# A change to a kernel

A Trainium2 kernel in raw Bass. Each change is traced through the code before it is run; then its result is given, and at the end why.

## The inputs

From the reference program:

~~~python
D_MODEL = 1024
BATCH = 1
SEQ = 512
DEPTH = 2
GRID_W = 64
CTX_LEN = 256
NORM_EPS = 1e-6
HEAD_DIM = D_MODEL // 16
GLA_HEADS = 4
GLA_DV = HEAD_DIM
GLA_DK = HEAD_DIM // 2
GLA_GATE_RANK = 16
GLA_TAU = 16.0
GLA_CHUNK = 64
NAT_HEADS = 4
NAT_DH = HEAD_DIM
NAT_WIN_R = 8
NAT_WIN_C = 16
DIFF_HEADS = 4
DIFF_DH = HEAD_DIM
Q_BLOCK = 128
ROPE_BASE = 10000.0
PEER_HEADS = 8
PEER_NKEYS = 128
PEER_EXPERTS = PEER_NKEYS * PEER_NKEYS
PEER_QDIM = 128
PEER_HALF = PEER_QDIM // 2
PEER_TOPK = 16
PEER_TOKEN_BLOCK = 128
GLA_WIDTH = GLA_HEADS * GLA_DV
NAT_WIDTH = NAT_HEADS * NAT_DH
DIFF_WIDTH = DIFF_HEADS * 2 * DIFF_DH
MIX_WIDTH = GLA_WIDTH + NAT_WIDTH + DIFF_WIDTH
PROJ_SIZES = (GLA_HEADS * GLA_DK, GLA_HEADS * GLA_DK, GLA_WIDTH, GLA_WIDTH, GLA_GATE_RANK, GLA_GATE_RANK,
              NAT_WIDTH, NAT_WIDTH, NAT_WIDTH, DIFF_WIDTH, DIFF_WIDTH, DIFF_WIDTH)
PROJ_WIDTH = sum(PROJ_SIZES)
kernel_name = "hybrid_gla_natten_diffattn_peer_dit"
def setup_inputs(seed: int = 0) -> dict:
    key = jax.random.key(seed)
    ks = jax.random.split(key, 21)
    D = D_MODEL
    def nrm(k, shape, s):
        return jax.random.normal(k, shape, jnp.float32) * s
    return {
        "x": nrm(ks[0], (BATCH, SEQ, D), 1.0),
        "c": nrm(ks[1], (BATCH, D), 1.0),
        "ctx": nrm(ks[2], (BATCH, CTX_LEN, D), 1.0),
        "c_ctx": nrm(ks[3], (D,), 1.0),
        "ada_w": nrm(ks[4], (DEPTH, D, 6 * D), 0.5 * D ** -0.5),
        "ada_b": nrm(ks[5], (DEPTH, 6 * D), 0.01),
        "norm1_g": 1.0 + nrm(ks[6], (DEPTH, D), 0.02),
        "norm2_g": 1.0 + nrm(ks[7], (DEPTH, D), 0.02),
        "w_in": nrm(ks[8], (DEPTH, D, PROJ_WIDTH), D ** -0.5),
        "gla_gate_up": nrm(ks[9], (DEPTH, 2, GLA_GATE_RANK, GLA_HEADS * GLA_DK), GLA_GATE_RANK ** -0.5),
        "gla_gate_b": 1.0 + nrm(ks[10], (DEPTH, 2, GLA_HEADS * GLA_DK), 0.1),
        "gla_norm_g": 1.0 + nrm(ks[11], (DEPTH, GLA_WIDTH), 0.02),
        "nat_rpb": nrm(ks[12], (DEPTH, NAT_HEADS, 2 * NAT_WIN_R - 1, 2 * NAT_WIN_C - 1), 0.1),
        "diff_lambda": nrm(ks[13], (DEPTH, 4, DIFF_DH), 0.1),
        "diff_norm_g": 1.0 + nrm(ks[14], (DEPTH, DIFF_WIDTH), 0.02),
        "w_out": nrm(ks[15], (DEPTH, MIX_WIDTH, D), MIX_WIDTH ** -0.5),
        "peer_wq": nrm(ks[16], (DEPTH, D, PEER_HEADS * PEER_QDIM), D ** -0.5),
        "peer_subkeys": nrm(ks[17], (DEPTH, 2, PEER_NKEYS, PEER_HALF), PEER_HALF ** -0.5),
        "peer_u": nrm(ks[18], (DEPTH, PEER_EXPERTS, D), D ** -0.5),
        "peer_v": nrm(ks[19], (DEPTH, PEER_EXPERTS, D), PEER_HEADS ** -0.5),
        "final_g": 1.0 + nrm(ks[20], (D,), 0.02),
    }
def setup_inputs(seed=0):
    import zlib
    import numpy as np
    out = dict(_drawn_inputs(seed))
    spreads = {}
    factors = {'ada_b': 3.184,
     'norm1_g': 5.821,
     'norm2_g': 15.387,
     'gla_gate_b': 5.074,
     'gla_norm_g': 8.0,
     'nat_rpb': 8.0,
     'diff_lambda': 5.866,
     'diff_norm_g': 37.867,
     'final_g': 8.747}
    for name, (base, spread) in spreads.items():
        noise = np.random.default_rng([zlib.crc32(name.encode()), seed]).standard_normal(out[name].shape)
        drawn = base * np.exp(spread * noise) if base else spread * noise
        out[name] = jnp.asarray(drawn.astype(out[name].dtype))
    for name, factor in factors.items():
        out[name] = (out[name] * factor).astype(out[name].dtype)
    return out
~~~

## The kernel

This version passes the check below. Parts that the changes do not touch are left out, as marked.

~~~python
from contextlib import ExitStack
from math import exp as _exp
import numpy as np
import concourse.bass as bass
from concourse import mybir
ALU = mybir.AluOpType
ACT = mybir.ActivationFunctionType
F32 = mybir.dt.float32
U8 = mybir.dt.uint8
U32 = mybir.dt.uint32
AX_X = mybir.AxisListType.X
P = 128
D = 1024
KD = D // P
# ... lines 15 to 25 left out
HEADS = 4
# ... lines 27 to 29 left out
NLEV = len(LEVELS) + 1
TAU = 16.0
PH, TOPK, NKEYS = 8, 16, 128
SLOTS = PH * TOPK
EXPERTS = NKEYS * NKEYS
RING = 8
NEG = -3.0e38
# ... lines 37 to 42 left out
    for a, pos in enumerate((t // GRID_W, t % GRID_W)):
# ... lines 44 to 50 left out
        same = j // (2 * s) == i // (2 * s)
# ... lines 52 to 58 left out
    iota = np.broadcast_to(np.arange(16, dtype=np.float32), (P, 16))
# ... lines 60 to 63 left out
class Stage:
    def __init__(self, nc, name):
        self.nc, self.name, self.sems, self.gathers, self.stack = nc, name, [], [], ExitStack()
    def sem(self, name):
        s = self.stack.enter_context(self.nc.semaphore(f"{self.name}_{name}"))
        self.sems.append(s)
        return s
    def sb(self, name, shape, dt=F32):
        return self.stack.enter_context(self.nc.sbuf_tensor(f"{self.name}_{name}", shape, dt))
    def ps(self, name, shape):
        return self.stack.enter_context(self.nc.psum_tensor(f"{self.name}_{name}", shape, F32))
    def __enter__(self):
        return self
    def __exit__(self, *e):
        if e[0] is None:
            with self.nc.Block() as block:
                @block.sync
                def _(sp):
                    for s in self.sems:
                        sp.sem_clear(s)
                if self.gathers:
                    @block.gpsimd
                    def _(pool):
                        pool.dma_reset()
# ... lines 88 to 100 stand in the diff
    return bass.AP(ap.tensor, ap.offset, [[0, n]] + [list(x) for x in ap.ap][-1:])
class Model:
    pass
def setup(nc, m):
    NC, RINGW = 12, 4
    with Stage(nc, "setup") as st:
        w = st.sb("ada", [P, RINGW, KD, 512])
        cond = st.sb("cond", [2 * KD, P])
        silu_rows = st.sb("silurows", [2 * KD, P])
        rows = st.sb("rows", [2, NC * 512])
        pad = st.sb("pad", [DEPTH * HEADS * 15, P])
        acc = st.ps("acc", [P, 4, 512])
        tr = st.ps("tr", [P, 512])
        consts, conds, biases, rpb = st.sem("consts"), st.sem("conds"), st.sem("biases"), st.sem("rpb")
        ada = [st.sem(f"ada{i}") for i in range(RINGW)]
        silu_ready, used, added = st.sem("silu"), st.sem("used"), st.sem("added")
# ... lines 117 to 173 left out
def norm_modulate(nc, m, l, gain, which, t0, HT, st, block, ht, rows_of, H=None, after=None, squares=True):
# ... lines 175 to 178 left out
    tr = st.ps("htr", [P, 2, 2, 512])
    rows, ssq, mean, root, inv = (st.sem(x) for x in ("mod_rows", "ssq", "mean", "root", "inv"))
    coef, hs, hb, trs, shifts = (st.sem(x) for x in ("coef", "hscaled", "h", "htr", "shifts"))
    ev0, ev1 = ht
    tiles = list(range(t0, NT))
# ... lines 184 to 259 left out
        acc = st.ps("acc", [P, BANKS, 512])
# ... lines 261 to 314 left out
        def sb(name, shape, dt=F32):
            return ctx.enter_context(nc.sbuf_tensor(name, shape, dt))
        m.X = sb("X", [P, NT, D])
        m.silu = sb("silu", [P, 2, KD])
# ... lines 319 to 321 left out
        m.ident = m.small[:, 0:P]
        m.block = m.small[:, P:P + 256]
        m.window = m.small[:, P + 256:P + 256 + GRID_W]
        m.iota = m.small[:, P + 256 + GRID_W:SMALL]
        m.ug = [ctx.enter_context(nc.semaphore(f"u_rows{i}")) for i in range(RING)]
        m.vg = [ctx.enter_context(nc.semaphore(f"v_rows{i}")) for i in range(RING)]
# ... lines 328 to 354 left out
def bcast(ap, at, n):
    dims = [list(x) for x in ap.ap]
    return bass.AP(ap.tensor, ap.offset, dims[:at] + [[0, n]] + dims[at:])
def stretch(ap, n):
    dims = [list(x) for x in ap.ap]
    assert dims[-1][1] == 1
    return bass.AP(ap.tensor, ap.offset, dims[:-1] + [[0, n]])
# ... lines 362 to 364 left out
    orders = [[0, 1, 2, 3, 4, 5], [1, 0, 5, 4, 3, 2]]
    with ExitStack() as ctx:
        def sb(name, shape):
            return ctx.enter_context(nc.sbuf_tensor(f"gla{l}_{name}", shape, F32))
        QT, KT = sb("QT", [P, TOK]), sb("KT", [P, TOK])
        B = sb("B", [P, 2, NT, P + 1])
        QW = sb("QW", [P, 2, TOK])
        S = sb("S", [P, 2, NT, 256])
        gla_gates(nc, m, l, PR, QT, KT, B, QW, S, orders)
        gla_scores(nc, m, l, t0, PR, Y, QT, KT, B, QW, S, orders)
def gla_gates(nc, m, l, PR, QT, KT, B, QW, S, orders):
    with Stage(nc, f"gates{l}") as st:
# ... lines 377 to 381 left out
        U = st.sb("U", [P, 2, 256])
        tr = st.ps("tr", [P, 2, 512])
        Z = st.ps("Z", [P, 2, 1024])
        acc = st.ps("acc", [P, 2, 512])
        small, btr, bready, trs, qk, evq, evk, evg, zs = (st.sem(x) for x in (
            "small", "btr", "bready", "trs", "qk", "evq", "evk", "evg", "zs"))
        lns, expd, expw, gs, minz, kw, ktr, kn, us, upd, chain, aux, args = (st.sem(x) for x in (
            "lns", "expd", "expw", "gs", "minz", "kw", "ktr", "kn", "us", "upd", "chain", "aux", "args"))
        zbs = st.sem("zbs")
        steps = [(d, n) for n in range(NT - 1) for d in range(2)]
        with nc.Block() as block:
# ... lines 393 to 433 left out
            def _(act):
# ... lines 435 to 451 left out
                    nc.scalar.activation(e3, first, ACT.Exp, scale=1.0 / TAU).then_inc(expw, 1)
                    nc.scalar.activation(g3, second, ACT.Exp, scale=1.0 / TAU).then_inc(expw, 1)
                    nc.scalar.activation(tot[:, d], B[:, d, :, P], ACT.Exp, scale=1.0 / TAU).then_inc(expd, 1)
                for i, (d, n) in enumerate(steps):
                    act.wait_ge(ktr, i + 1)
# ... lines 457 to 463 stand in the diff
                dve.wait_ge(btr, 1)
                nc.vector.tensor_copy(bcol[:], acc[:, 0, 0:2]).then_inc(bready, 1)
                for t in range(NT):
                    dve.wait_ge(trs, t + 1)
                    nc.vector.tensor_scalar(QT[:, t * P:(t + 1) * P], tr[:, t % 2, 0:P], 32 ** -0.5, None, ALU.mult).then_inc(evq, 1)
                    nc.vector.tensor_copy(GT[:, :, t * P:(t + 1) * P], tr[0:16, t % 2, 2 * P:4 * P].rearrange(
                        "p (d n) -> p d n", d=2)).then_inc(evg, 1)
                dve.wait_ge(bready, 1)
                for d in range(2):
                    dve.wait_ge(zs, d + 1)
                    nc.vector.tensor_scalar(g[:, d], Z[:, d, 0:TOK], bcol[:, d:d + 1], None, ALU.add).then_inc(zbs, 1)
                for d in range(2):
# ... lines 476 to 478 left out
                    for t in range(NT):
                        ins = nc.vector.tensor_tensor_scan(B[:, d, t, 1:P + 1], ones[:], g[:, d, t * P:(t + 1) * P], 0.0,
# ... lines 481 to 500 left out
def gla_scores(nc, m, l, t0, PR, Y, QT, KT, B, QW, S, orders):
    tiles = [(d, t) for d in range(2) for t in range(t0, NT)]
    n_dir = NT - t0
    BANKS = 6
    POOL_HEADS = 2
    with Stage(nc, f"glascore{l}") as st:
        levels = st.sb("levels", [P, NLEV, P])
        masks = st.sb("masks", [P, 2, NLEV, P], U8)
        K = st.sb("K", [P, 3, NLEV - 1, P])
        Q = st.sb("Q", [P, 2, NLEV, HEADS, P])
        A = st.sb("A", [P, 2, HEADS, P])
        sc = st.ps("sc", [P, BANKS, 512])
        O = st.ps("O", [P, 2, 512])
# ... lines 514 to 656 left out
def attention(nc, m, l, PR, Y, kind):
    diff = kind == "diff"
    maps = 2 if diff else 1
    last = l == DEPTH - 1
    CQ = 4 if diff else 2
# ... lines 662 to 670 left out
    with Stage(nc, f"{kind}{l}") as st:
        QT, KT = st.sb("QT", [P, CQ, 2, TOK]), st.sb("KT", [P, CQ, TOK])
        E = st.sb("E", [P, 2, maps, TOK])
        AT = st.sb("AT", [P, 2, TOK])
        stat = st.sb("stat", [P, 3, 16])
        S = st.ps("S", [P, 2, 1024])
        tr = st.ps("tr", [P, 2, 512])
        O = st.ps("O", [P, 2, 512])
        names = ("prep", "evq", "evk", "scores", "negs", "exps", "sums", "chain", "probs", "trs", "eva", "evb", "outs",
                 "oev")
        prep, evq, evk, scores, negs, exps, sums, chain, probs, trs, eva, evb, outs, oev = (st.sem(x) for x in names)
# ... lines 682 to 688 left out
        else:
# ... lines 690 to 697 left out
            g_gains, g_silus, g_chain, g_mean, g_root = (st.sem(x) for x in ("ggains", "gsilus", "gchain", "gmean", "groot"))
            rotary, biases, biased, pchain = st.sem("rotary"), st.sem("biases"), st.sem("biased"), st.sem("pchain")
        with nc.Block() as block:
            @block.sync
            def _(sp):
# ... lines 703 to 709 left out
                for half in range(2):
                    for h in range(HEADS):
                        src = bass.AP(row.tensor, (l * HEADS + h) * 15 * GRID_W * P + GRID_W - 1, [[P - 1, GRID_W], [GRID_W * P, 15], [1, GRID_W]])
                        sp.dma_start(bias[GRID_W * half:GRID_W * half + GRID_W, h, half:half + 15], src).then_inc(biases, 16)
            @block.gpsimd
# ... lines 715 to 721 stand in the diff
                    nc.gpsimd.tensor_tensor(b[:, h], b[:, h], bcast(m.window, 1, 14), ALU.add).then_inc(biased, 1)
                pool.wait_ge(rotary, 16)
                for t in range(CT, NT):
                    cos = bcast(rope[:, t - CT, 0:64], 1, 8)
                    sin = rope[:, t - CT, 64:128].rearrange("p (a h f) -> p a h f", a=2, h=2)
                    for c0 in (DQ, DK):
# ... lines 728 to 730 left out
                        for half in range(2):
                            src = x.rearrange("p (g a h f) -> p g a h f", g=8, a=2, h=2)[:, :, :, 1 - half]
                            dst = r2[:].rearrange("p (g a h f) -> p g a h f", g=8, a=2, h=2)[:, :, :, half]
                            ins = nc.gpsimd.tensor_tensor(dst, src, bcast(sin[:, :, half], 1, 8), ALU.mult)
# ... lines 735 to 737 left out
            def _(pe):
                for t in range(NT):
# ... lines 740 to 742 left out
                    for c in range(CQ):
                        mm = nc.tensor.transpose(S[:, t % 2, 512 + c * P:512 + (c + 1) * P], PR[:, t, k0 + c * P:k0 + (c + 1) * P], m.ident)
                    for c in range(CQ if t >= tq else 0):
                        mm = nc.tensor.transpose(S[:, t % 2, c * P:(c + 1) * P], PR[:, t, q0 + c * P:q0 + (c + 1) * P], m.ident)
# ... lines 747 to 789 left out
            def _(act):
# ... lines 791 to 831 left out
                for u in range(N):
# ... lines 833 to 838 left out
                    nc.scalar.activation(AT[:, u % 2, 0:n], tr[:, 0, 0:n], ACT.Copy).then_inc(eva, 1)
                    if diff and u >= 2:
                        final(u - 2)
                    if not diff and u == SILU_AT:
                        nc.scalar.activation(g_silu[:, tq:NT], PR[:, tq:NT, GR:GR + 256], ACT.Silu).then_inc(g_silus, 1)
                    if not diff and u == ROOT_AT:
                        act.wait_ge(g_mean, 1)
                        nc.scalar.activation(g_stat[:, 2, 0:n_out * HEADS], g_stat[:, 1, 0:n_out * HEADS], ACT.Sqrt).then_inc(g_root, 1)
                if diff:
                    final(N - 2)
# ... lines 849 to 855 stand in the diff
                    dve.wait_ge(prep, t + 1)
                    nc.vector.tensor_copy(KT[:, :, t * P:(t + 1) * P], S[:, t % 2, 512:512 + CQ * P].rearrange(
                        "p (c n) -> p c n", n=P)).then_inc(evk, 1)
                if diff:
                    dve.wait_ge(loads, 16)
                    nc.vector.tensor_tensor_reduce(out=sq[:, 0:64], in0=lam[:, 0], in1=lam[:, 1], scale=1.0, scalar=0.0,
                                                   op0=ALU.mult, op1=ALU.add, accum_out=lamv[:, 0:1])
                    nc.vector.tensor_tensor_reduce(out=sq[:, 64:128], in0=lam[:, 2], in1=lam[:, 3], scale=1.0, scalar=0.0,
                                                   op0=ALU.mult, op1=ALU.add, accum_out=lamv[:, 1:2]).then_inc(lams, 1)
# ... lines 865 to 884 left out
                def combine(u):
# ... lines 886 to 889 left out
                    if diff:
# ... lines 891 to 893 left out
                        nc.vector.scalar_tensor_tensor(out=E[:, s, 0, 0:nk], in0=E[:, s, 1, 0:nk], scalar=stat[:, r, 10:11],
                                                       in1=E[:, s, 0, 0:nk], op0=ALU.mult, op1=ALU.add).then_inc(probs, 1)
                    elif wide[u]:
                        link(nc.vector.tensor_tensor(stat[:, r, 6:7], stat[:, r, 4:5], stat[:, r, 5:6], ALU.add))
                        link(nc.vector.reciprocal(stat[:, r, 8:9], stat[:, r, 6:7]))
                    else:
                        link(nc.vector.reciprocal(stat[:, r, 8:9], stat[:, r, 4:5]))
                def final(u):
                    t, h = units[u]
# ... lines 903 to 909 stand in the diff
                        done(nc.vector.tensor_tensor(g_sq[:, tq:NT], o, o, ALU.mult))
                    elif step == 1:
                        done(nc.vector.tensor_reduce(g_stat[:, 0, 0:n], g_sq[:, tq:NT].rearrange("p t (h v) -> p (t h) v", v=64),
                                                     AX_X, ALU.add))
                    elif step == 2:
                        nc.vector.tensor_scalar(g_stat[:, 1, 0:n], g_stat[:, 0, 0:n], 1.0 / 64, EPS, ALU.mult, ALU.add).then_inc(g_mean, 1)
# ... lines 916 to 949 left out
def out_project(nc, m, l, t0, Y):
    tiles = list(range(t0, NT))
    n = len(tiles) * HEADS
    rstat = m.rstat
    with Stage(nc, f"out{l}") as st:
        w = st.sb("w", [P, KD, D])
        gate = st.sb("gate", [P, 2, D])
        YT = st.sb("YT", [P, KD, TOK])
        part = st.sb("part", [P, 2, 512])
        tr = st.ps("tr", [P, 2, 2, 512])
        acc = st.ps("acc", [P, 4, 512])
        gain, junk = st.sb("gain", [P, 512]), st.sb("junk", [P, D])
        squared = st.sem("squared")
        gains, means, roots, chain, normed = (st.sem(x) for x in ("gains", "means", "roots", "chain", "normed"))
        ws, gates, trs, ev0, ev1, prods, scaled, added = (st.sem(x) for x in (
            "w", "gates", "trs", "ev0", "ev1", "prods", "scaled", "added"))
        with nc.Block() as block:
# ... lines 967 to 973 left out
            def _(pe):
                for i, t in enumerate(tiles):
# ... lines 976 to 978 left out
                    for k in range(KD):
                        if k == KD // 2:
                            pe.wait_ge(normed, i + 1)
                        mm = nc.tensor.transpose(tr[:, i % 2, k // 4, (k % 4) * P:(k % 4 + 1) * P],
# ... lines 983 to 985 left out
                for i, t in enumerate(tiles):
                    pe.wait_ge(ev0, i + 1)
                    pe.wait_ge(ev1, i + 1)
                    for half in range(2):
# ... lines 990 to 992 left out
                        for k in range(KD):
                            mm = nc.tensor.matmul(acc[:, j % 4], YT[:, k, t * P:(t + 1) * P], w[:, k, half * 512:(half + 1) * 512],
# ... lines 995 to 997 left out
            def _(act):
                act.wait_ge(means, 1)
                nc.scalar.activation(rstat[:, 2, 0:n], rstat[:, 1, 0:n], ACT.Sqrt).then_inc(roots, 1)
                for i, t in enumerate(tiles):
                    act.wait_ge(trs, i + 1)
                    nc.scalar.activation(YT[:, 0:4, t * P:(t + 1) * P], tr[:, i % 2, 0].rearrange("p (k n) -> p k n", n=P),
                                         ACT.Copy).then_inc(ev0, 1)
                for i, t in enumerate(tiles):
                    act.wait_ge(added, 2 * i + 2)
                    if i:
                        act.wait_ge(squared, i)
# ... lines 1009 to 1015 stand in the diff
                dve.wait_ge(roots, 1)
                link(nc.vector.reciprocal(rstat[:, 3, 0:n], rstat[:, 2, 0:n]))
                def evacuate(i):
                    t = tiles[i]
                    dve.wait_ge(trs, i + 1)
                    nc.vector.tensor_copy(YT[:, 4:8, t * P:(t + 1) * P],
                                          tr[:, i % 2, 1].rearrange("p (k n) -> p k n", n=P)).then_inc(ev1, 1)
                for i, t in enumerate(tiles):
                    for h in range(HEADS):
                        o = Y[:, t, 512 + h * 128:640 + h * 128]
                        ins = nc.vector.scalar_tensor_tensor(out=o, in0=o, scalar=rstat[:, 3, i * HEADS + h:i * HEADS + h + 1],
# ... lines 1027 to 1048 left out
def finish(nc, m, out):
    with Stage(nc, "finish") as st:
        g, junk, stat, y = st.sb("g", [P, D]), st.sb("junk", [P, D]), st.sb("stat", [P, 4, LT]), st.sb("y", [P, LT, D])
        rows, ssq, mean, root, inv, ys, stored = (st.sem(x) for x in ("rows", "ssq", "mean", "root", "inv", "y", "stored"))
        with nc.Block() as block:
# ... lines 1054 to 1069 left out
            def _(dve):
# ... lines 1071 to 1076 left out
                for t in range(LT):
                    nc.vector.scalar_tensor_tensor(out=y[:, t], in0=m.X[:, CT + t], scalar=stat[:, 3, t:t + 1], in1=g[:],
                                                   op0=ALU.mult, op1=ALU.mult).then_inc(ys, 1)
def peer(nc, m, l, t0):
    with ExitStack() as ctx:
        def sb(name, shape, dt=F32):
            return ctx.enter_context(nc.sbuf_tensor(f"peer{l}_{name}", shape, dt))
        H = sb("H", [P, NT, D])
        QT = sb("QT", [P, PH, TOK])
        sub = sb("sub", [P, NKEYS])
        s = Model()
        s.QT, s.sub, s.H = QT, sub, H
        s.val, s.idx = sb("val", [P, 2, PH, TOPK]), sb("idx", [P, 2, PH, TOPK], U32)
# ... lines 1090 to 1096 stand in the diff
        with nc.sbuf_tensor(f"H2T{l}", [P, KD, TOK], F32) as HT:
            peer_queries(nc, m, l, t0, HT, s)
        s.turned = sb("turned", [P, 2, P], U32)
        s.dots, s.gelu, s.w = sb("dots", [P, 2, SLOTS]), sb("gelu", [P, SLOTS]), sb("w", [P, SLOTS])
        s.U, s.V = sb("U", [P, RING, D]), sb("V", [P, RING, D])
        s.spread = sb("spread", [P, P * 32])
        s.G, s.part_out = sb("G", [P, 2, D]), sb("partout", [P, D])
        if l + 1 < DEPTH:
            s.ada, s.rows = sb("ada", [P, KD, 256]), sb("adarows", [2, 512])
        peer_tiles(nc, m, l, t0, s)
def peer_queries(nc, m, l, t0, HT, s):
    spans = [(t0 * P, t0 * P + 256), (t0 * P + 256, TOK)]
    work = [(h, a, b) for a, b in spans for h in range(PH)]
    SEARCH_AT = [3, 7, 10, 12] if t0 == 0 else [3, 7, 11, 15]
    SOFT_AFTER = 13 if t0 == 0 else 15
    with Stage(nc, f"query{l}") as st:
        w = st.sb("w", [P, KD, D])
        rows = st.sb("rows", [NKEYS, 2, 64])
        scratch = st.sb("scratch", [P, 6, D])
        acc = st.ps("acc", [P, 2, 512])
        ps = st.ps("keys", [P, 2, 512])
        sems = search_sems(st)
        ws = [st.sem("w0"), st.sem("w1")]
        ht = st.sem("ht0"), st.sem("ht1")
        keys, trs, turned, prods = (st.sem(x) for x in ("keys", "trs", "turned", "prods"))
        with nc.Block() as block:
# ... lines 1123 to 1130 left out
            def _(pe):
                pe.wait_ge(keys, 16)
                nc.tensor.transpose(ps[:, 0, 0:NKEYS], rows[:].rearrange("n s d -> n (s d)"), m.ident).then_inc(trs, 1)
                for i, (h, a, b) in enumerate(work):
# ... lines 1135 to 1143 left out
                    if i >= 2:
                        pe.wait_ge(sems.queries, i - 1)
                    for k in range(KD):
                        mm = nc.tensor.matmul(acc[:, i % 2, 0:b - a], w[:, k, h * P:(h + 1) * P], HT[:, k, a:b],
                                              start=k == 0, stop=k == KD - 1)
                    mm.then_inc(prods, 1)
            @block.scalar
            def _(act):
                for i, (h, a, b) in enumerate(work):
                    act.wait_ge(prods, i + 1)
                    nc.scalar.activation(s.QT[:, h, a:b], acc[:, i % 2, 0:b - a], ACT.Copy).then_inc(sems.queries, 1)
                    if i == SOFT_AFTER:
# ... lines 1156 to 1167 stand in the diff
    for n in range(2 * step, 2 * step + 2):
# ... lines 1169 to 1235 stand in the diff
    T = len(tiles)
    GROUPS, GROUP = 32, 4
    RGROUPS = RING // GROUP
    u_rows, v_rows = (m.a[n].rearrange("l e d -> (l e) d") for n in ("peer_u", "peer_v"))
    more = l + 1 < DEPTH
# ... lines 1241 to 1248 stand in the diff
        ps = st.ps("keys", [P, 2, 512])
        tr = st.ps("tr", [P, 512])
        mod = st.ps("mod", [P, 512])
        sems = search_sems(st)
        ug, vg = m.ug, m.vg
        st.gathers = ug + vg
        dots, gelus, weights, sums, scaled, zeroed, gates = (st.sem(x) for x in (
            "dots", "gelus", "weights", "vsums", "scaled", "zeroed", "gates"))
        etr, wtr, turned, spread = (st.sem(x) for x in ("etr", "wtr", "turned", "spread"))
# ... lines 1258 to 1289 stand in the diff
                    sp.dma_start(s.G[:, stream], row_bcast(mod_row(m, l, stream, 5))).then_inc(gates, 16)
                if more:
                    w, b = m.ada_w[l + 1].rearrange("(k p) n -> p k n", p=P), m.ada_b[l + 1:l + 2]
                    for i in range(CHUNKS):
                        if i:
                            sp.wait_ge(modded, i)
                        sp.dma_start(s.ada[:], w[:, :, i * CW:(i + 1) * CW]).then_inc(adas, 16)
                        if i % 2 == 0:
                            if i:
                                sp.wait_ge(stored, 16 * (i // 2))
                            for row in range(2):
                                sp.dma_start(s.rows[row:row + 1], b[:, i * CW:(i + 2) * CW]).then_inc(rows_in, 16)
# ... lines 1302 to 1307 left out
            def _(act):
                act.wait_ge(zeroed, 1)
                for j in range(T + 1):
                    if j:
                        act.wait_ge(dots, SLOTS * j)
                        if j > 1:
                            act.wait_ge(weights, j - 1)
                        nc.scalar.activation(s.gelu[:], s.dots[:, (j - 1) % 2], ACT.Gelu_apprx_tanh).then_inc(gelus, 1)
                        act.wait_ge(wtr, j)
                        act.wait_ge(sums, GROUPS * (j - 1))
                        for g in range(GROUP):
                            place = bass.AP(s.spread[:].tensor, g * 32 * 32, [[P * 32, P], [33, 32]])
                            ins = nc.scalar.activation(place, tr[:, P + 32 * g:P + 32 * g + 32], ACT.Copy)
                        ins.then_inc(spread, 1)
                    if j + 1 < T:
# ... lines 1323 to 1368 stand in the diff
                        dve.wait_ge(gates, 16 * len(streams))
# ... lines 1370 to 1383 stand in the diff
                        nc.vector.tensor_tensor_reduce(out=s.U[:, n % RING], in0=s.U[:, n % RING], in1=s.H[:, tiles[j]],
                                                       scale=1.0, scalar=0.0, op0=ALU.mult, op1=ALU.add,
# ... lines 1386 to 1408 stand in the diff
    from concourse import mybir as _mybir
    from concourse.bass_utils import run_bass_kernel_spmd as _run
    nc = _bacc.Bacc("TRN2", target_bir_lowering=False, num_devices=1)
    arrays, args = {}, {}
    for name, a in list(inputs.items()) + list(shape_constants().items()):
        a = _np.ascontiguousarray(a)
        arrays[f"in_{name}_dram"] = a
        args[name] = nc.dram_tensor(f"in_{name}_dram", a.shape, _mybir.dt.from_np(a.dtype), kind="ExternalInput").ap()
# ... lines 1417 to 1420 left out
~~~

## The check

Each version is built for the chip and then run in the instruction-level simulator with its race detector on. The run must end, and the outputs must be finite and agree with the reference within bounds. A version can fail by a data race, a semaphore race, a deadlock, NaN or inf, wrong values, a read of memory that it has not written, or a refusal by the build. The simulator fills memory that was never written with NaN and refuses most reads of bytes that still belong to an earlier tile.

## Change 1, to the kernel above

~~~diff
--- before.py
+++ after.py
@@ -88,13 +88,17 @@
                         for s in self.gathers:
                             pool.sem_clear(s)
         self.stack.close()
-def linker(eng, sem):
-    count = [0]
-    def link(ins):
-        count[0] += 1
-        ins.then_inc(sem, 1)
-        eng.wait_ge(sem, count[0])
-    return link
+class Chain:
+    def __init__(self, eng, sem):
+        self.eng, self.sem, self.count = eng, sem, 0
+    def mark(self, ins):
+        self.count += 1
+        ins.then_inc(self.sem, 1)
+        return self.count
+    def hold(self, at):
+        self.eng.wait_ge(self.sem, at)
+    def __call__(self, ins):
+        self.hold(self.mark(ins))
 def load(eng, dst, src, sem):
     eng.dma_start(dst, src).then_inc(sem, 16)
 def row_bcast(ap, n=P):
@@ -457,7 +461,7 @@
                     nc.scalar.activation(KN[:, d, orders[d][n]], tr[:, i % 2, 0:P], ACT.Copy).then_inc(kn, 1)
             @block.vector
             def _(dve):
-                link = linker(dve, chain)
+                link = Chain(dve, chain)
                 nc.vector.memset(ones[:], 1.0)
                 nc.vector.memset(B[:, :, :, 0:1], 0.0)
                 link(nc.vector.memset(S[:, :, 0], 0.0))
@@ -715,7 +719,7 @@
             def _(pool):
                 if diff:
                     return
-                link = linker(pool, pchain)
+                link = Chain(pool, pchain)
                 pool.wait_ge(biases, 128)
                 b = bias[:, :, 1:15]
                 for h in range(HEADS):
@@ -849,7 +853,7 @@
                     final(N - 1)
             @block.vector
             def _(dve):
-                link = linker(dve, chain)
+                link = Chain(dve, chain)
                 nc.vector.memset(QT[64:128, :, 0], 0.0).then_inc(zeroed, 1)
                 nc.vector.memset(QT[0:64, :, 1], 0.0).then_inc(zeroed, 1)
                 for t in range(NT):
@@ -903,7 +907,7 @@
                     dve.wait_ge(outs, u + 1)
                     nc.vector.tensor_scalar(Y[:, t, y0 + h * dv:y0 + (h + 1) * dv], O[:, u % 2, 0:dv], stat[:, u % 3, 8:9],
                                             None, ALU.mult).then_inc(oev, 1)
-                done = None if diff else linker(dve, g_chain)
+                done = None if diff else Chain(dve, g_chain)
                 def gla_output(step):
                     o, n = Y[:, tq:NT, 0:256], n_out * HEADS
                     if step == 0:
@@ -1009,7 +1013,7 @@
                     nc.scalar.activation(junk[:], m.X[:, t], ACT.Square, accum_out=m.ssq[:, t:t + 1]).then_inc(squared, 1)
             @block.vector
             def _(dve):
-                link = linker(dve, chain)
+                link = Chain(dve, chain)
                 nc.vector.tensor_scalar(rstat[:, 1, 0:n], rstat[:, 0, 0:n], 1.0 / 128, EPS, ALU.mult, ALU.add).then_inc(means, 1)
                 dve.wait_ge(gains, 16)
                 link(nc.vector.tensor_scalar(gain[:], gain[:], 1.0 - lam_init(l), None, ALU.mult))
@@ -1090,7 +1094,7 @@
         s.top, s.pos = sb("top", [P, PH, TOPK]), sb("pos", [P, PH, TOPK], U32)
         s.rest, s.cand = sb("rest", [P, 2, NKEYS]), sb("cand", [P, 256])
         s.idxf, s.part, s.partf = sb("idxf", [P, 2, PH, TOPK]), sb("part", [P, 2, SLOTS], U32), sb("partf", [P, 2, SLOTS])
-        s.hot, s.sel = sb("hot", [P, SLOTS, TOPK]), sb("sel", [P, 3, SLOTS])
+        s.hot, s.sel = sb("hot", [P, SLOTS // 2, TOPK]), sb("sel", [P, 3, SLOTS])
         s.soft, s.sums = sb("soft", [P, SLOTS]), sb("sums", [P, 2, PH])
         s.chosen, s.expert, s.gate = sb("chosen", [P, 2, SLOTS]), sb("expert", [P, 2, SLOTS], U32), sb("gate", [P, 2, SLOTS])
         s.iota = m.iota
@@ -1156,12 +1160,13 @@
                         softmax_exp(nc, act, s, sems, 0)
             @block.vector
             def _(dve):
-                link = linker(dve, sems.chain)
+                link = Chain(dve, sems.chain)
                 dve.wait_ge(trs, 1)
                 nc.vector.tensor_copy(s.sub[:], ps[:, 0, 0:NKEYS]).then_inc(turned, 1)
-                for h in range(PH):
-                    search(nc, dve, link, s, sems, ps, h)
-                select(nc, dve, link, s, sems, l, 0, 0)
+                for _ in retrieve(nc, dve, link, s, sems, ps, l, 0, 0):
+                    pass
+def key_place(ps, n, half):
+    return ps[:, half, n % 2 * NKEYS:(n % 2 + 1) * NKEYS]
 def key_scores(nc, pe, s, sems, ps, step, queries):
     if step:
         pe.wait_ge(sems.searched, 2 * step)
@@ -1169,67 +1174,107 @@
         h = n % PH
         for half in range(2):
             rows = slice(64 * half, 64 * half + 64)
-            mm = nc.tensor.matmul(ps[:, half, n % 2 * NKEYS:(n % 2 + 1) * NKEYS], queries[rows, h],
+            mm = nc.tensor.matmul(key_place(ps, n, half), queries[rows, h],
                                   s.sub[rows], start=True, stop=True)
     mm.then_inc(sems.keyed, 1)
 def search(nc, dve, link, s, sems, ps, n):
     h = n % PH
     dve.wait_ge(sems.keyed, n // 2 + 1)
-    cols = slice(n % 2 * NKEYS, (n % 2 + 1) * NKEYS)
     val, idx = s.val[:, :, h], s.idx[:, :, h]
+    score = [key_place(ps, n, half) for half in range(2)]
     for half in range(2):
-        ins = nc.vector.max(val[:, half, 0:8], ps[:, half, cols])
-    link(ins)
+        ins = nc.vector.max(val[:, half, 0:8], score[half])
+    at = link.mark(ins)
+    yield
+    link.hold(at)
     for half in range(2):
-        nc.vector.max_index(idx[:, half, 0:8], val[:, half, 0:8], ps[:, half, cols])
-        ins = nc.vector.match_replace(s.rest[:, half], val[:, half, 0:8], ps[:, half, cols], NEG)
+        nc.vector.max_index(idx[:, half, 0:8], val[:, half, 0:8], score[half])
+        ins = nc.vector.match_replace(s.rest[:, half], val[:, half, 0:8], score[half], NEG)
     ins.then_inc(sems.searched, 1)
+    yield
     dve.wait_ge(sems.searched, n + 1)
     for half in range(2):
         ins = nc.vector.max(val[:, half, 8:16], s.rest[:, half])
-    link(ins)
+    at = link.mark(ins)
+    yield
+    link.hold(at)
     for half in range(2):
         nc.vector.max_index(idx[:, half, 8:16], val[:, half, 8:16], s.rest[:, half])
     cand = s.cand[:].rearrange("p (i j) -> p i j", j=TOPK)
-    link(nc.vector.tensor_tensor(cand, stretch(val[:, 0].rearrange("p (i o) -> p i o", o=1), TOPK), bcast(val[:, 1], 1, TOPK), ALU.add))
+    at = link.mark(nc.vector.tensor_tensor(cand, stretch(val[:, 0].rearrange("p (i o) -> p i o", o=1), TOPK),
+                                           bcast(val[:, 1], 1, TOPK), ALU.add))
+    yield
+    link.hold(at)
     top, pos, rest = s.top[:, h], s.pos[:, h], s.rest[:].rearrange("p a b -> p (a b)")
-    link(nc.vector.max(top[:, 0:8], s.cand[:]))
+    at = link.mark(nc.vector.max(top[:, 0:8], s.cand[:]))
+    yield
+    link.hold(at)
     nc.vector.max_index(pos[:, 0:8], top[:, 0:8], s.cand[:])
-    link(nc.vector.match_replace(rest, top[:, 0:8], s.cand[:], NEG))
-    link(nc.vector.max(top[:, 8:16], rest))
-    link(nc.vector.max_index(pos[:, 8:16], top[:, 8:16], rest))
+    at = link.mark(nc.vector.match_replace(rest, top[:, 0:8], s.cand[:], NEG))
+    yield
+    link.hold(at)
+    at = link.mark(nc.vector.max(top[:, 8:16], rest))
+    yield
+    link.hold(at)
+    at = link.mark(nc.vector.max_index(pos[:, 8:16], top[:, 8:16], rest))
+    yield
+    link.hold(at)
 def select(nc, dve, link, s, sems, l, j, place):
     largest = s.top[:, :, 0:1]
     nc.vector.tensor_tensor(s.soft[:].rearrange("p (h k) -> p h k", k=TOPK), s.top[:], stretch(largest, TOPK),
                             ALU.subtract).then_inc(sems.shifted, 1)
     pos = s.pos[:].rearrange("p h k -> p (h k)")
     nc.vector.tensor_scalar(s.part[:, 0], pos, 4, None, ALU.logical_shift_right)
-    nc.vector.tensor_scalar(s.part[:, 1], pos, 15, None, ALU.bitwise_and)
-    link(nc.vector.tensor_copy(s.idxf[:], s.idx[:]))
-    link(nc.vector.tensor_copy(s.partf[:], s.part[:]))
+    at = link.mark(nc.vector.tensor_scalar(s.part[:, 1], pos, 15, None, ALU.bitwise_and))
+    yield
+    link.hold(at)
+    nc.vector.tensor_copy(s.idxf[:], s.idx[:])
+    at = link.mark(nc.vector.tensor_copy(s.partf[:], s.part[:]))
+    yield
+    HH = PH // 2
     for half in range(2):
-        link(nc.vector.tensor_tensor(s.hot[:], stretch(s.partf[:, half].rearrange("p (n o) -> p n o", o=1), TOPK),
-                                     bcast(s.iota, 1, SLOTS), ALU.is_equal))
-        hot = s.hot[:].rearrange("p (h k) j -> p h k j", h=PH)
-        link(nc.vector.tensor_tensor(hot, hot, bcast(s.idxf[:, half], 2, TOPK), ALU.mult))
-        link(nc.vector.tensor_reduce(s.sel[:, half], s.hot[:], AX_X, ALU.add))
-    link(nc.vector.scalar_tensor_tensor(out=s.sel[:, 2], in0=s.sel[:, 0], scalar=float(NKEYS), in1=s.sel[:, 1],
-                                        op0=ALU.mult, op1=ALU.add))
-    link(nc.vector.tensor_scalar(s.chosen[:, place], s.sel[:, 2], float(l * EXPERTS), None, ALU.add))
+        for a in range(0, PH, HH):
+            heads = slice(a * TOPK, (a + HH) * TOPK)
+            link.hold(at)
+            at = link.mark(nc.vector.tensor_tensor(s.hot[:], stretch(s.partf[:, half, heads].rearrange("p (n o) -> p n o", o=1), TOPK),
+                                                   bcast(s.iota, 1, HH * TOPK), ALU.is_equal))
+            yield
+            link.hold(at)
+            hot = s.hot[:].rearrange("p (h k) j -> p h k j", h=HH)
+            at = link.mark(nc.vector.tensor_tensor(hot, hot, bcast(s.idxf[:, half, a:a + HH], 2, TOPK), ALU.mult))
+            yield
+            link.hold(at)
+            at = link.mark(nc.vector.tensor_reduce(s.sel[:, half, heads], s.hot[:], AX_X, ALU.add))
+            yield
+    link.hold(at)
+    at = link.mark(nc.vector.scalar_tensor_tensor(out=s.sel[:, 2], in0=s.sel[:, 0], scalar=float(NKEYS), in1=s.sel[:, 1],
+                                                  op0=ALU.mult, op1=ALU.add))
+    yield
+    link.hold(at)
+    at = link.mark(nc.vector.tensor_scalar(s.chosen[:, place], s.sel[:, 2], float(l * EXPERTS), None, ALU.add))
     dve.wait_ge(sems.soft, j + 1)
     soft = s.soft[:].rearrange("p (h k) -> p h k", k=TOPK)
-    link(nc.vector.tensor_reduce(s.sums[:, 0], soft, AX_X, ALU.add))
-    link(nc.vector.reciprocal(s.sums[:, 1], s.sums[:, 0]))
-    link(nc.vector.tensor_tensor(s.gate[:, place].rearrange("p (h k) -> p h k", k=TOPK), soft,
-                                 stretch(s.sums[:, 1].rearrange("p (h o) -> p h o", o=1), TOPK), ALU.mult))
+    also = link.mark(nc.vector.tensor_reduce(s.sums[:, 0], soft, AX_X, ALU.add))
+    yield
+    link.hold(at)
     nc.vector.tensor_copy(s.expert[:, place], s.chosen[:, place]).then_inc(sems.chosen, 1)
+    link.hold(also)
+    at = link.mark(nc.vector.reciprocal(s.sums[:, 1], s.sums[:, 0]))
+    yield
+    link.hold(at)
+    nc.vector.tensor_tensor(s.gate[:, place].rearrange("p (h k) -> p h k", k=TOPK), soft,
+                            stretch(s.sums[:, 1].rearrange("p (h o) -> p h o", o=1), TOPK), ALU.mult).then_inc(sems.gated, 1)
+def retrieve(nc, dve, link, s, sems, ps, l, j, place):
+    for h in range(PH):
+        yield from search(nc, dve, link, s, sems, ps, PH * j + h)
+    yield from select(nc, dve, link, s, sems, l, j, place)
 def softmax_exp(nc, act, s, sems, j):
     act.wait_ge(sems.shifted, j + 1)
     nc.scalar.activation(s.soft[:], s.soft[:], ACT.Exp).then_inc(sems.soft, 1)
 def search_sems(st):
     sems = Model()
-    sems.queries, sems.keyed, sems.searched, sems.shifted, sems.soft, sems.chosen, sems.chain = (
-        st.sem(x) for x in ("queries", "keyed", "searched", "shifted", "soft", "chosen", "chain"))
+    sems.queries, sems.keyed, sems.searched, sems.shifted, sems.soft, sems.chosen, sems.gated, sems.chain = (
+        st.sem(x) for x in ("queries", "keyed", "searched", "shifted", "soft", "chosen", "gated", "chain"))
     return sems
 def peer_tiles(nc, m, l, t0, s):
     tiles = list(range(t0, NT))
@@ -1241,8 +1286,13 @@
     CW = 256
     CHUNKS = 6 * D // CW
     MOD_AT, MOD_ADD = [4, 10, 16, 22], [56, 104]
-    STEP_AT, SEARCH_AT, SELECT_AT = [0, 6, 12, 18], [10 + 11 * h for h in range(PH)], 100
-    EXPERTS_AT, WEIGHTS_AT, OUT_AT = 8, 5, 16
+    STEP_AT, SIDE_AT = [0, 4, 8, 12], 8
+    EXPERTS_AT, WEIGHTS_AT, WTR_AT = 9, 2, 1
+    LAG = 16
+    OUT_AT, TURNED_AT = LAG + 12, 48
+    U_ALL, V_ALL = T * SLOTS, T * SLOTS
+    FIRST_V = SLOTS + LAG
+    TAIL = U_ALL - FIRST_V
     streams = [0, 1] if t0 < CT else [0]
     with Stage(nc, f"tile{l}") as st:
         acc = st.ps("acc", [P, 2, 2, 512])
@@ -1258,32 +1308,45 @@
         adas, rows_in, modded, added, stored = (st.sem(x) for x in ("adas", "rowsin", "modded", "added", "stored"))
         def token(k):
             return 32 * (k % GROUP) + k // GROUP
+        def v_slot(v):
+            if v < TAIL:
+                return s.V[:, v % RING], vg[v % RING], 16 * (v // RING + 1)
+            q = v - TAIL
+            if q % (2 * RING) < RING:
+                return s.V[:, q % RING], vg[q % RING], 16 * (TAIL // RING + q // (2 * RING) + 1)
+            return s.U[:, q % RING], ug[q % RING], 16 * (U_ALL // RING + q // (2 * RING) + 1)
         with nc.Block() as block:
             @block.gpsimd
             def _(pool):
-                for j in range(T + 1):
-                    if j == 0:
+                for n in range(FIRST_V + V_ALL):
+                    j, k = n // SLOTS, n % SLOTS
+                    if n == 2 * RING:
                         nc.gpsimd.memset(s.spread[:], 0.0).then_inc(zeroed, 1)
-                    if 0 < j < T:
-                        pool.wait_ge(sems.chosen, j)
-                    if j:
-                        pool.wait_ge(turned, j)
-                    for k in range(SLOTS):
-                        if j < T:
-                            n = j * SLOTS + k
-                            if n >= RING:
-                                pool.wait_ge(dots, n - RING + 1)
-                            pool.indirect_dma_start(s.U[:, n % RING], None, u_rows, bass.IndirectOffsetOnAxis(
-                                ap=s.expert[:, j % 2, k:k + 1], axis=0)).then_inc(ug[n % RING], 16)
-                        if j:
-                            n = (j - 1) * SLOTS + k
-                            if n >= RING and n % GROUP == 0:
-                                pool.wait_ge(sums, n // GROUP - RGROUPS + 1)
-                            e = token(k)
-                            pool.indirect_dma_start(s.V[:, n % RING], None, v_rows, bass.IndirectOffsetOnAxis(
-                                ap=s.turned[:, (j - 1) % 2, e:e + 1], axis=0)).then_inc(vg[n % RING], 16)
-                for done in ug + vg:
-                    pool.wait_ge(done, 16 * (T * SLOTS // RING))
+                    if n < U_ALL:
+                        if j and k == 0:
+                            pool.wait_ge(sems.chosen, j)
+                        if n >= RING:
+                            pool.wait_ge(dots, n - RING + 1)
+                        pool.indirect_dma_start(s.U[:, n % RING], None, u_rows, bass.IndirectOffsetOnAxis(
+                            ap=s.expert[:, j % 2, k:k + 1], axis=0)).then_inc(ug[n % RING], 16)
+                    v = n - FIRST_V
+                    if v >= 0:
+                        i, e = v // SLOTS, token(v % SLOTS)
+                        if v % SLOTS == 0:
+                            pool.wait_ge(turned, i + 1)
+                        if v % GROUP == 0:
+                            if TAIL + RING <= v < TAIL + 2 * RING:
+                                pool.wait_ge(dots, U_ALL - RING + v % RING + GROUP)
+                            elif v >= TAIL + 2 * RING:
+                                pool.wait_ge(sums, v // GROUP - 2 * RGROUPS + 1)
+                            elif v >= RING:
+                                pool.wait_ge(sums, v // GROUP - RGROUPS + 1)
+                        place, done, _ = v_slot(v)
+                        pool.indirect_dma_start(place, None, v_rows, bass.IndirectOffsetOnAxis(
+                            ap=s.turned[:, i % 2, e:e + 1], axis=0)).then_inc(done, 16)
+                for v in range(V_ALL - 2 * RING, V_ALL):
+                    _, done, count = v_slot(v)
+                    pool.wait_ge(done, count)
             @block.sync
             def _(sp):
                 for stream in streams:
@@ -1323,46 +1386,52 @@
                         softmax_exp(nc, act, s, sems, j)
             @block.tensor
             def _(pe):
-                for j in range(T + 1):
-                    if j:
+                for G in range((FIRST_V + V_ALL) // GROUP):
+                    j, g = G // GROUPS, G % GROUPS
+                    if j + 1 < T and g in STEP_AT:
+                        i = STEP_AT.index(g)
+                        queries = s.QT[:, :, tiles[j + 1] * P:(tiles[j + 1] + 1) * P]
+                        key_scores(nc, pe, s, sems, ps, 4 * j + i, queries)
+                    if more and j < CHUNKS // 4 and g in MOD_AT:
+                        i = 4 * j + MOD_AT.index(g)
+                        pe.wait_ge(adas, 16 * (i + 1))
+                        if i >= 2 and i % 2 == 0:
+                            pe.wait_ge(added, i // 2)
+                        for k in range(KD):
+                            mm = nc.tensor.matmul(mod[0:2, i % 2 * CW:i % 2 * CW + CW], m.silu[:, :, k], s.ada[:, k],
+                                                  start=k == 0, stop=k == KD - 1)
+                        mm.then_inc(modded, 1)
+                    if 0 < j <= T and g == WTR_AT:
                         pe.wait_ge(weights, j)
-                        pe.wait_ge(turned, min(j, T))
+                        pe.wait_ge(turned, j)
+                        if j > 1:
+                            pe.wait_ge(spread, j - 1)
                         nc.tensor.transpose(tr[:, P:2 * P], s.w[:], m.ident).then_inc(wtr, 1)
-                        pe.wait_ge(spread, j)
-                    for g in range(GROUPS):
-                        if j + 1 < T and g in STEP_AT:
-                            i = STEP_AT.index(g)
-                            queries = s.QT[:, :, tiles[j + 1] * P:(tiles[j + 1] + 1) * P]
-                            key_scores(nc, pe, s, sems, ps, 4 * j + i, queries)
-                        if more and j < CHUNKS // 4 and g in MOD_AT:
-                            i = 4 * j + MOD_AT.index(g)
-                            pe.wait_ge(adas, 16 * (i + 1))
-                            if i >= 2 and i % 2 == 0:
-                                pe.wait_ge(added, i // 2)
-                            for k in range(KD):
-                                mm = nc.tensor.matmul(mod[0:2, i % 2 * CW:i % 2 * CW + CW], m.silu[:, :, k], s.ada[:, k],
-                                                      start=k == 0, stop=k == KD - 1)
-                            mm.then_inc(modded, 1)
-                        if j < T and g == EXPERTS_AT:
-                            if j:
-                                pe.wait_ge(sems.chosen, j)
-                            nc.tensor.transpose(tr[:, 0:P], s.chosen[:, j % 2], m.ident).then_inc(etr, 1)
+                    if j < T and g == EXPERTS_AT:
                         if j:
-                            if g == 0 and j >= 3:
-                                pe.wait_ge(scaled, j - 2)
-                            for i in range(GROUP):
-                                n = (j - 1) * SLOTS + g * GROUP + i
-                                pe.wait_ge(vg[n % RING], 16 * (n // RING + 1))
-                            for half in range(2):
-                                for i in range(GROUP):
-                                    n, e = (j - 1) * SLOTS + g * GROUP + i, 32 * i + g
-                                    mm = nc.tensor.matmul(acc[32 * i:32 * i + 32, (j - 1) % 2, half], s.spread[:, e * 32:e * 32 + 32],
-                                                          s.V[:, n % RING, 512 * half:512 * half + 512],
-                                                          start=g == 0, stop=g == GROUPS - 1)
-                            mm.then_inc(sums, 1)
+                            pe.wait_ge(sems.chosen, j)
+                            pe.wait_ge(spread, j)
+                        nc.tensor.transpose(tr[:, 0:P], s.chosen[:, j % 2], m.ident).then_inc(etr, 1)
+                    V = G - FIRST_V // GROUP
+                    if V >= 0:
+                        i, g = V // GROUPS, V % GROUPS
+                        if g == 0:
+                            pe.wait_ge(spread, i + 1)
+                            if i >= 2:
+                                pe.wait_ge(scaled, i - 1)
+                        for c in range(GROUP):
+                            _, done, count = v_slot(V * GROUP + c)
+                            pe.wait_ge(done, count)
+                        for half in range(2):
+                            for c in range(GROUP):
+                                e = 32 * c + g
+                                mm = nc.tensor.matmul(acc[32 * c:32 * c + 32, i % 2, half], s.spread[:, e * 32:e * 32 + 32],
+                                                      v_slot(V * GROUP + c)[0][:, 512 * half:512 * half + 512],
+                                                      start=g == 0, stop=g == GROUPS - 1)
+                        mm.then_inc(sums, 1)
             @block.vector
             def _(dve):
-                link = linker(dve, sems.chain)
+                link = Chain(dve, sems.chain)
                 def add_out(j):
                     dve.wait_ge(sums, GROUPS * (j + 1))
                     if j == 0:
@@ -1370,14 +1439,18 @@
                     stream = 1 if tiles[j] < CT else 0
                     nc.vector.tensor_tensor(s.part_out[:], acc[:, j % 2].rearrange("p a b -> p (a b)"), s.G[:, stream],
                                             ALU.mult).then_inc(scaled, 1)
+                    yield
                     dve.wait_ge(scaled, j + 1)
                     link(nc.vector.tensor_tensor(m.X[:, tiles[j]], m.X[:, tiles[j]], s.part_out[:], ALU.add))
                 def weigh(j):
                     dve.wait_ge(gelus, j + 1)
                     if j:
+                        dve.wait_ge(sems.gated, j)
                         dve.wait_ge(wtr, j)
                     nc.vector.tensor_tensor(s.w[:], s.gate[:, j % 2], s.gelu[:], ALU.mult).then_inc(weights, 1)
                 for j in range(T):
+                    finding = retrieve(nc, dve, link, s, sems, ps, l, j, (j + 1) % 2) if j + 1 < T else iter(())
+                    adding = add_out(j - 2) if j >= 2 else iter(())
                     for k in range(SLOTS):
                         n = j * SLOTS + k
                         dve.wait_ge(ug[n % RING], 16 * (n // RING + 1))
@@ -1386,23 +1459,22 @@
                                                        accum_out=s.dots[:, j % 2, k:k + 1]).then_inc(dots, 1)
                         if j and k == WEIGHTS_AT:
                             weigh(j - 1)
-                        if j >= 2 and k == OUT_AT:
-                            add_out(j - 2)
-                        if k == 4 * EXPERTS_AT + 8:
+                        if k in (OUT_AT, OUT_AT + 2):
+                            next(adding, None)
+                        elif k == TURNED_AT:
                             dve.wait_ge(etr, j + 1)
                             nc.vector.tensor_copy(s.turned[:, j % 2], tr[:, 0:P]).then_inc(turned, 1)
-                        if j + 1 < T and k in SEARCH_AT:
-                            search(nc, dve, link, s, sems, ps, PH * j + SEARCH_AT.index(k))
-                        if j + 1 < T and k == SELECT_AT:
-                            select(nc, dve, link, s, sems, l, j, (j + 1) % 2)
+                        elif k >= SIDE_AT:
+                            next(finding, None)
                         if more and k in MOD_ADD:
                             i = 2 * j + MOD_ADD.index(k)
                             dve.wait_ge(modded, 2 * (i + 1))
                             dve.wait_ge(rows_in, 32 * (i + 1))
                             nc.vector.tensor_tensor(s.rows[:], s.rows[:], mod[0:2], ALU.add).then_inc(added, 1)
                 weigh(T - 1)
-                add_out(T - 2)
-                add_out(T - 1)
+                for j in (T - 2, T - 1):
+                    for _ in add_out(j):
+                        pass
 def kernel(**inputs):
     import numpy as _np
     import concourse.bacc as _bacc
~~~

### Trace

1. The hunks, in order.
- `linker` becomes class `Chain`, with `mark`, `hold` and `__call__`. It touches `chain`, `pchain`, `g_chain` and `sems.chain`.
- Five call sites outside peer construct `Chain`.
- `s.hot` shrinks from [P,128,16] to [P,64,16].
- `peer_queries` drains the generator `retrieve`, and `key_place` names the `ps` columns.
- `search` and `select` become generators, `select` works `hot` in halves, and a new semaphore `gated` is made.
- `peer_tiles` gets new constants: `LAG`, `FIRST_V`, `TAIL`, `SIDE_AT`, `WTR_AT`, `TURNED_AT`.
- `v_slot` lets late V rows use `s.U` with `ug`.
- The Pool loop is re-timed over n, and the PE loop over G. Among the moved waits are those on `spread`, `turned`, `scaled` and `chosen`.
- The DVE loop steps `finding` and `adding`.

2. `Chain`. `__call__` is `self.hold(self.mark(ins))`: one increment, then a wait for that count, as before. A `hold(at)` with a later mark outstanding occurs once, in `select` (`at`, then `also`). Both increments come from VectorE, whose queue is strict FIFO by the Trainium skill's TensorE page, so count `at` belongs to the intended instruction. Closed. Call sites in omitted lines cannot be checked.

3. `search`, read after write on one engine. The Trainium skill's VectorE page warns that DRAIN does not make this safe, so each dependency needs its wait.
- First max, mark, yield, hold, then `max_index` and `match_replace`.
- `rest` is guarded by `searched`, n+1.
- `val[8:16]` is held before `max_index` and before `cand`.
- `cand` is held before `max`, and `top[0:8]` before `match_replace`.
- `rest` is held before the next max, `top[8:16]` before the last `max_index`, and `pos` by the final hold.

Every old link has its hold. Closed.

4. `select`.
- `part` is held before the `partf` copy. `idxf` and `partf` are covered by `at`, held at the top of the first `hot` pass.
- With HH=4, the output is [P,64,16]. `partf[:, half, heads]` stretched is [P,64,16], and `iota` broadcast over 64 matches.
- The product views `hot` as [P,4,16,16]. `bcast(idxf[:, half, a:a+4], 2, 16)` is [P,4,16,16]. The reduce gives 64 columns, a=4 giving 64:128.
- The reduce is held before `hot` is rewritten and before `sel` is read.
- `chosen` is held before `expert`, `also` before the reciprocal, and `at` before `gate`.

The `gate` write no longer has a wait behind it, so who orders its reader? `weigh(j)` has `dve.wait_ge(sems.gated, j)`. Loop j-1 raises `gated` to j, so the reader is covered. Tile 0's gate comes from the query stage, across the block boundary, which already carried the unwaited `expert` copy. Closed.

5. Does `finding` finish inside one tile? `search` has 8 yields, so 64 for eight heads. `select` has 2+12+3=17. That is 81 yields and 82 `next` calls. Available k are 8..127 less 28, 30 and 48: 117. Calls 1-20 fall at k=8..27, call 21 at 29, calls 22-38 at 31..47, and call 39 at 49, so call 82 is at k=92. `adding` needs two calls, at 28 and 30. Closed.

6. `v_slot`. For T=6, U_ALL=768, FIRST_V=144 and TAIL=624=78·8. For T=4 they are 512, 144 and 368=46·8.
- v=623: V slot 7, count 16·78. v=624: q=0, V slot 0, count 16·79, the next increment.
- v=632: q=8, U slot 0, count 16·97, following U's 96 uses.
- v=767: q=143, U slot 7, count 16·(96+8+1).

The tail is 144=9·16, and the closing Pool waits over the last 16 v cover all sixteen semaphores.

7. Ring reuse.
- v=8 waits `sums` 1, which is group 0.
- v=624 waits 155; group 154 holds v=616..619. Correct.
- v=632 waits `dots` 768-8+0+4=764, so U rows 760..763 have been reduced. v=636 waits 768.
- v=640 waits `sums` 160-4+1=157, so group 156 (v=624..627) has been read.

The in-place write `out=s.U[...]` by VectorE also ends before `dots`. Each slot has one gather outstanding per semaphore, so no wait can be met by a different transfer. Closed.

8. `s.turned[:, i % 2]` is rewritten at DVE tile i+2, k=48. Can a V gather of tile i still be reading offsets? DVE waits `etr` i+3, issued by PE at G=32(i+2)+9. Before it PE has waited for V groups below 32(i+2)+9-36=32(i+1)+5, which includes all of tile i. Closed. `s.expert` is rewritten at k=91 of tile j, after DVE has waited for every U gather of tile j-1.

9. Bank `tr`, shared by PE, ACT and DVE.
- `wtr` j at G=32j+1 waits `turned` j, so DVE's read is over, and `spread` j-1.
- `etr` at G=32j+9 waits `spread` j, so ACT's read is over.
- DVE reads only after `etr`, and the next `wtr` waits `turned` j+1.

No two engines meet in the bank, the collision the Trainium skill's PSUM page warns of. For j=0 nothing precedes. The last `wtr` is at G=32T+1; G ends at 32T+35, where `0 < j <= T` shuts out T+1.

10. `s.spread` and `acc`. ACT waits `sums` 32(j-1) before rewriting `spread`, reached at G=32j+3. PE waits `spread` j at G=32j+4, so there is no cycle. For tile i≥2, `acc` parity waits `scaled` i-1, from `add_out(i-2)` at DVE tile i, k=28, itself needing G=32i+3. Tiles T-2 and T-1 are added after the loop. The memset at n=16 precedes ACT through `zeroed`.

11. Could PE's key steps deadlock against the rings? A PE stop at G stops Pool at n=4G+8, after U gather n is issued.
- g=4: needs `searched` 8j+2, call 10, k=17; Pool stops at 24.
- g=8: call 26, k=35; stop at 40.
- g=12: call 42, k=52; stop at 56.

DVE reaches each in time. The `keyed` waits at k=24, 42 and 59 follow those steps. `turned` at k=48 needs G=32j+9, past the g=8 step. `mod` at g=16 needs `added` from k=56; the stop is at 72. k=56 needs chunk g=10, which is before g=12.

12. ACT cycle. DVE waits `soft` j+1 at k=90. ACT reaches that exp after `spread` j, needing `wtr` j (weights at k=2) and V gathers through n=128j+15. Both lie behind k=90. In the tail, `weights` T needs only U rows and ACT. Closed.

13. Other rewrites. `dots` parity is protected by the `gelus` wait in `weigh`, `s.w` by `wtr`, and `gelu` by `weights`. `ps` is rewritten after `searched`, the last read of each pair. `hot` frees 4 KiB per partition, and no allocation grows.

14. Weighing. No fault was found. The riskiest new access is the V gather into `s.U`, closed by `pool.wait_ge(dots, U_ALL - RING + v % RING + GROUP)` and the exact `ug` counts. The nearest to a hang is the g=12 step, 52 against 56, and it holds. The omitted lines and any missed rule about outstanding marks leave some doubt. The forecast is a pass.

Verdict before the run: it passes the check (chance of passing: 88 in 100).

### Result

The version passed the check. It also gave the right result on a Trainium2 chip.

## Why change 1 passed

A near version failed with a data race:

~~~text
PsumBankConflict: PSUM bank conflict (core 0): PE WRITE(query0_keys) and the earlier PE WRITE(query0_keys) both use PSUM bank 2, partitions 0-31, and nothing orders them: the earlier instruction is PE instruction #1544 and engine PE is only synchronized with PE instructions through #1535. PSUM collision: two Tensor Engine matmuls from different row tiles (stationary operands at SBUF partitions 0 and 64, tiling mode 64x128) write the same PSUM bank quadrant (partitions 0-127 and 0-127) without ordering. The PE array runs different row tiles of one tiling mode concurrently; on trn2 this is NRT error 1004 (PSUM_COLLISION) at 4 or more fp32 columns per matmul and silently wrong sums at 1-2 colum [cut]
~~~

From that version to this one:

~~~diff
--- before.py
+++ after.py
@@ -1167,6 +1167,5 @@
                     pass
 def key_place(ps, n, half):
-    at = (n % 2 * 2 + half) * NKEYS
-    return ps[:, n // 2 % 2, at:at + NKEYS]
+    return ps[:, half, n % 2 * NKEYS:(n % 2 + 1) * NKEYS]
 def key_scores(nc, pe, s, sems, ps, step, queries):
     if step:
~~~

The place that could break is the pair of key matmuls for one head. `queries[rows, h]` and `s.sub[rows]` start at partition 0 for half 0 and at partition 64 for half 1, so they are different row tiles. Nothing waits between them; only the last `mm` increments `sems.keyed`. The Trainium skill's PSUM page says different row tiles may not write one bank at the same time, and that software must keep them apart.

`key_place` does so by returning `ps[:, half, ...]`. `ps` is [P, 2, 512], so each half has its own bank of 512 fp32. The two heads of a step share a bank but come from the same row tile, at columns 0:128 and 128:256. The next step waits for `searched`.

The near version indexed the bank by `n // 2 % 2` and put both halves in it at different columns. Its message names exactly that: two PE writes to `query0_keys` in bank 2, "different row tiles (stationary operands at SBUF partitions 0 and 64, tiling mode 64x128)", unordered. The message numbers the earlier write (#1544) and the last instruction that PE is synchronized with (#1535), but gives no number for the later write and no source line; the pair is likely the two halves of neighbouring matmuls. Disjoint columns do not help, since the conflict is per bank and quadrant. The kernel before the change already used `ps[:, half, ...]`.

The trace in hindsight. The forecast was right, but no step tests the row-tile rule. Step 13 closes `ps` only with "rewritten after `searched`", which orders a step against earlier reads, not the two halves against each other; step 1 merely says `key_place` names the columns. Step 12 is false in "`weights` T needs only U rows and ACT": `weigh(T - 1)` also waits for `sems.gated` and for `wtr` T-1 from PE. Both come earlier, so no cycle follows. Step 4 closes tile 0's `gate` by analogy with the `expert` copy across the block boundary, without a line of its own. The recounts hold: 81 yields, call 82 at k=92, key steps at k=17, 35, 52 against stops 24, 40, 56. The pass settles the ring reuse and tile 0 doubts for this run.

To carry over. When a change moves the PSUM placement of matmuls whose operands start at different row partitions, check that unordered matmuls of different row tiles of one tiling mode never share a bank and quadrant; disjoint columns do not protect them.
